# Block stack of mLSTM, attention, recurrent layers and gated feed-forward networks

A Trainium2 kernel in Tile, and a series of changes to it. Each change is traced through the code, then its result is given.

The kernel keeps the activations of 512 tokens in `self.x`, with split copies in `self.xh` and `self.xl`, and each weight product in `pre`, `ffn` and `out_part` is the three matmuls of `mm3` into one of eight PSUM banks. In `ffn` the first two weight blocks go through `pre`, and the pairs p = 1 to 10 use seven products per pair, in which four weight blocks q = 0 to 3 and four activation blocks are combined by sums before the matmuls and the products are combined after them. `fetch` streams raw weights into seven places, `weight` forms and splits the combinations, `product` multiplies and `after` adds the results up to `h[p]`. Normalisation work is queued as generators in `self.side`, which `tick` and `flush` advance. Dependencies between traced instructions, slots and semaphores are derived from the order in which the code writes the accesses.

## The inputs

The reference program's inputs, by name, type and shape:

~~~text
x: float32 [1, 512, 1024]
ffn_w_in: float32 [2, 2, 1024, 5632]
ffn_w_out: float32 [2, 2, 2816, 1024]
ln_g: float32 [2, 3, 1024]
ln_b: float32 [2, 3, 1024]
ml_w_in: float32 [1, 1024, 3088]
ml_gate_b: float32 [1, 16]
ml_norm_g: float32 [1, 1024]
ml_w_out: float32 [1, 1024, 1024]
at_w_in: float32 [1, 1024, 1536]
at_sink: float32 [1, 16]
at_w_out: float32 [1, 1024, 1024]
w_in_2: float32 [2, 1024, 3352]
w_out_2: float32 [2, 1024, 1024]
hg_lb_logits_2: float32 [2, 512]
hg_gnorm_2: float32 [2, 128]
q_gain_2: float32 [2, 64]
k_gain_2: float32 [2, 3, 64]
cmp_pe_k_2: float32 [2, 32, 64]
cmp_w1_k_2: float32 [2, 2048, 256]
cmp_w2_k_2: float32 [2, 256, 64]
cmp_pe_v_2: float32 [2, 32, 64]
cmp_w1_v_2: float32 [2, 2048, 256]
cmp_w2_v_2: float32 [2, 256, 64]
w_ffn_in_2: float32 [2, 1024, 5632]
w_ffn_out_2: float32 [2, 2816, 1024]
norm_mix_2: float32 [2, 1024]
norm_ffn_2: float32 [2, 1024]
~~~

## The kernel

This version passes the check below. Parts that the changes do not touch are left out, as marked.

~~~python
from collections import deque
from contextlib import ExitStack
import numpy as np
import concourse.bass as bass
import concourse.tile as tile
from concourse import mybir
F32 = mybir.dt.float32
F32R = mybir.dt.float32r
I32 = mybir.dt.int32
AF = mybir.ActivationFunctionType
OP = mybir.AluOpType
AX = mybir.AxisListType
PSUM = bass.MemoryType.PSUM
T = 512
D = 1024
KD = 8
NM = 22
ALPHA = (2 * 2) ** 0.25
LN_EPS = 1e-5
RMS_EPS = 1e-6
HA, HB, HT = slice(0, 256), slice(256, 512), slice(0, 512)
NEG = -1e30
NX, NK = 3, 4
LS = 3
T4 = 6
MC = 50.0
P0 = 0
FT = 2
PACE2, Y3 = 2.0, 1.0
MP, MF = 4, 3
AP, AF_, AK = 2, 3, 1
PACE = 2.0
SLOTS = [h for p in [(i, i + 4) for i in range(4)] + [(i + 8, i + 12) for i in range(4)] for h in p]
SLOPES = [float(np.exp2(np.float32(-8.0 * (h + 1) / 16))) for h in range(16)]
CONST = {}
# ... lines 36 to 42 left out
NC_CONST = _lay()
class Core:
    def __init__(self, ctx, tc, consts):
        self.tc, self.nc = tc, tc.nc
        nc = self.nc
        c = self.const = ctx.enter_context(tc.tile_pool(name="const", bufs=1))
        self.shared = ctx.enter_context(tc.tile_pool(name="b2", bufs=1))
        self.small = ctx.enter_context(tc.tile_pool(name="small", bufs=2))
        self.act = ctx.enter_context(tc.tile_pool(name="act", bufs=1))
        self.wraw = ctx.enter_context(tc.tile_pool(name="wraw", bufs=3))
        self.wsp = ctx.enter_context(tc.tile_pool(name="wsp", bufs=3))
        self.tmp = ctx.enter_context(tc.tile_pool(name="tmp", bufs=2))
        self.ps = ctx.enter_context(tc.tile_pool(name="ps", bufs=8, space=PSUM))
        self.fill(c, 32)
        self.x = [self.act.tile([128, T], F32, name=f"x{d}") for d in range(KD)]
        self.xh = [self.act.tile([128, T], F32R, name=f"xh{d}") for d in range(KD)]
        self.xl = [self.act.tile([128, T], F32R, name=f"xl{d}") for d in range(KD)]
        self.ident = c.tile([128, 128], F32, name="ident")
        ones = self.tmp.tile([128, T], F32, name="sq")[:, :128]
        nc.vector.memset(ones, 1.0)
        nc.gpsimd.affine_select(self.ident, ones, pattern=[[1, 128]], compare_op=OP.is_equal, fill=0.0, base=0,
                                channel_multiplier=-1)
        self.one1 = c.tile([128, 1], F32, name="one1")
        nc.vector.memset(self.one1, 1.0)
        self.mhalf = c.tile([128, 8], F32, name="mhalf")
        nc.vector.memset(self.mhalf, -0.5)
        self.onec = c.tile([128, 1], F32, name="onec")
        nc.vector.memset(self.onec, 1.0 / D)
        self.pivot = {}
        for n in (2, 4, 6):
            self.pivot[n] = c.tile([128, 1], F32, name=f"pivot{n}")
            nc.vector.memset(self.pivot[n], 1.0 / (128 * n))
        self.clock, self.side, self.ahead, self.behind = 0.0, [], [], None
        self.tv = self.ta = 0.0
        self.cc = c.tile([128, NC_CONST], F32, name="cc")
        self.consts = consts
    def fill(self, pool, n):
        pool.tile([128, n // 4], F32, name="fill")
    def later(self, gen, tag=None):
        self.side.append([self.clock, gen, tag])
        self.tick(0.0)
    def tick(self, cost):
        self.clock += cost
        for s in list(self.side):
            while s in self.side and s[0] <= self.clock:
                d = next(s[1], None)
                if d is None:
                    self.side.remove(s)
                else:
                    s[0] = self.clock + d
    def flush(self, *tags):
        while mine := [s for s in self.side if not tags or s[2] in tags]:
            s = min(mine, key=lambda s: s[0])
            if next(s[1], None) is None:
                self.side.remove(s)
    def v(self, n, after=0.0):
        self.tv = max(self.tv, after) + 0.07 + n / 960
        return self.tv + 0.1
    def a(self, n, after=0.0):
        self.ta = max(self.ta, after) + 0.2 + n / 1400
        return self.ta + 0.1
    def run(self, *gens):
        now = 0.0
        st = [[g, w, 0.0, None, 0.0] for g, w in gens]
        while st:
            ready = []
            for s in st:
                if s[3] is not None and s[3]():
                    s[2], s[3] = max(s[2], now), None
                if s[3] is None:
                    ready.append(s)
            if not ready:
                assert self.side
                self.flush()
                continue
            able = [s for s in ready if s[4] <= self.clock]
            if not able:
                self.tick(min(s[4] for s in ready) - self.clock + 1e-6)
                continue
            s = min(able, key=lambda s: s[2])
            now = max(now, s[2])
            r = next(s[0], None)
            if r is None:
                st.remove(s)
            elif callable(r):
                s[3] = r
            elif isinstance(r, tuple):
                s[4] = r[1]
            else:
                s[2] += r / s[1]
                self.tick(r)
    def load_consts(self):
        self.nc.sync.dma_start(self.cc, self.consts)
    def k(self, name, i=0, n=1):
        at, _ = CONST[name]
        return self.cc[:, at + i:at + i + n]
    def bank(self):
        return self.ps.tile([128, T], F32, name="b")
    def split(self, h, l, src, act=True):
        nc = self.nc
        if act:
            nc.scalar.activation(h, src, AF.Copy)
        else:
            nc.vector.tensor_copy(h, src)
        nc.vector.tensor_sub(l, src, h.bitcast(F32))
    def raw(self, src, n):
        if self.ahead:
            return self.ahead.pop()
        w = self.wraw.tile([128, 1024], F32, name="wr")
        self.nc.sync.dma_start(w[:, :n], src)
        return w
    def weights(self, src, n=1024, at=None):
# ... lines 155 to 163 left out
        else:
            h = self.wsp.tile([128, 1024], F32R, name="wh")
            l = self.wsp.tile([128, 1024], F32R, name="wl")
# ... lines 167 to 169 left out
        return h, l
    def mm3(self, out, w, k, xh, xl, start, stop):
        mm = self.nc.tensor.matmul
        wh, wl = w if k is None else (a[k // 4][:, k % 4 * 128:k % 4 * 128 + 128] if isinstance(a, tuple) else a[:, k * 128:(k + 1) * 128]
                  for a in w)
        mm(out, wh, xh, start=start, stop=False)
        mm(out, wh, xl, start=False, stop=False)
        mm(out, wl, xh, start=False, stop=stop)
    def load_x(self, xT, s):
        nc = self.nc
        for d in range(KD):
            nc.sync.dma_start(self.x[d][:, s], xT[:, d, s])
            self.split(self.xh[d][:, s], self.xl[d][:, s], self.x[d][:, s], act=d % 2 == 0)
    def pre(self, srcs, ats=(), then=None):
        ws = [self.weights(s, at=a) for s, a in zip(srcs, (None,) * (len(srcs) - len(ats)) + tuple(ats))]
        ps = [self.bank() for _ in srcs]
        if self.behind:
            self.behind()
            self.behind = None
        for s in (HA, HB):
            self.flush(s.start)
            if then:
                then(s)
            for k in range(KD):
                for w, p in zip(ws, ps):
                    self.mm3(p[:, s], w, k, self.xh[k][:, s], self.xl[k][:, s], k == 0, k == KD - 1)
                    self.tick(0.33)
        return ps
    def gemms(self, jobs):
        units = deque()
        for j in jobs:
            if j[0] == "a":
                units.append((j[1], 1024))
            else:
                units.extend((s, 2 * j[2]) for s in j[1])
        ready = deque()
        def nxt():
            while units and len(ready) < 2:
                ready.append(self.weights(*units.popleft()))
            return ready.popleft()
        for j in jobs:
            if j[0] == "a":
# ... lines 212 to 235 left out
    def ffn(self, w_in, w_out, half, post, tail=None, normed=False):
        nc, tc = self.nc, self.tc
        NP2 = NM // 2
        with tc.tile_pool(name="h", bufs=1) as hp:
            def wide(name, bufs=1, dt=F32R):
                return hp.tile([128, 1024], dt, name=name, bufs=bufs)
            h = [None] * NP2
            form, staged = {}, {}
            parts = {"b11": (0, HA), "b12": (0, HB), "b21": (4, HA), "b22": (4, HB)}
            def whole(s):
                for i, n in enumerate(parts):
                    k0, t = parts[n]
                    if normed and t is s:
                        staged[n] = wide(f"h{1 + i}", dt=F32)
                        for k in range(4):
                            nc.vector.tensor_add(staged[n][:, k * 256:k * 256 + 256], self.xh[k0 + k][:, t].bitcast(F32),
                                                 self.xl[k0 + k][:, t].bitcast(F32))
            def stage():
                sub, stt = nc.vector.tensor_sub, nc.vector.scalar_tensor_tensor
                if normed:
                    b = staged
                    o = {"t1": b["b11"], "t2": b["b22"], "t3": b["b12"], "t4": b["b21"]}
                    g = lambda n, k: b[n]
                    ks = (None,)
                else:
                    o = {f"t{i}": wide(f"h{i}", dt=F32) for i in range(1, 5)}
                    g = lambda n, k: self.x[parts[n][0] + k][:, parts[n][1]]
                    ks = range(4)
                q = lambda n, k: o[n] if k is None else o[n][:, k * 256:k * 256 + 256]
                def put(n):
                    form[n] = wide(n + "h"), wide(n + "l")
                    self.split(*form[n], o[n])
                for k in ks:
                    sub(q("t1", k), g("b11", k), g("b12", k))
                for k in ks:
                    sub(q("t3", k), g("b22", k), g("b12", k))
                for k in ks:
                    stt(q("t2", k), q("t1", k), -1.0, g("b22", k), op0=OP.mult, op1=OP.subtract)
                put("t2")
                for k in ks:
                    stt(q("t4", k), q("t2", k), -1.0, g("b21", k), op0=OP.mult, op1=OP.subtract)
                put("t3")
                put("t1")
                staged["t4"] = o["t4"]
            def moving(n, k):
                if n in ("p1", "p2"):
                    k, s = (k, HA) if n == "p1" else (k + 4, HA)
                elif n in ("p3", "p4"):
                    k, s = (k + 4, HB) if n == "p3" else (k, HB)
                else:
                    a, b = form[{"p5": "t1", "p6": "t2", "p7": "t3"}[n]]
                    return a[:, k * 256:k * 256 + 256], b[:, k * 256:k * 256 + 256]
                return self.xh[k][:, s], self.xl[k][:, s]
            loads = deque((p, q) for ps in [(1, 2)] + [(p,) for p in range(3, NP2)] for qs in ((0, 1), (2, 3))
                          for p in ps for q in qs)
            slots, raws, n = [None] * 7, {}, [0]
            def fetch():
                while loads:
                    i = n[0] % 7
                    if slots[i] is not None:
                        return
                    p, q = slots[i] = loads.popleft()
                    w = self.wraw.tile([128, 1024], F32, name="wr") if i < 3 else wide("er", 4, F32)
                    j, r = divmod(q, 2)
                    nc.sync.dma_start(w.rearrange("p (m c) -> p m c", m=2),
                                      w_in[2 * p:2 * p + 2, :, j, r * T:r * T + T].rearrange("m p c -> p m c"))
                    raws[p, q] = w
                    n[0] += 1
            def drop(*pq):
                slots[slots.index(pq)] = None
                raws.pop(pq)
                fetch()
            held = {}
            def weight(st):
                p, x = st
                g = lambda q: raws[p, q]
                if x == "p6":
                    held["s2", p] = wide("s2", dt=F32)
                    nc.vector.tensor_add(held["s2", p], g(0), g(3))
                elif x == "p5":
                    nc.vector.tensor_add(g(2), g(2), g(3))
                src = {"p1": lambda: g(0), "p2": lambda: g(1), "p6": lambda: held["s2", p], "p7": lambda: g(0),
                       "p5": lambda: g(2), "p3": lambda: g(1), "p4": lambda: g(3)}[x]()
                wh = self.wsp.tile([128, 1024], F32R, name="wh")
                wl = self.wsp.tile([128, 1024], F32R, name="wl")
                self.split(wh, wl, src)
                if x == "p2":
                    nc.vector.tensor_add(g(0), g(0), g(2))
                elif x == "p7":
                    nc.vector.tensor_add(g(1), g(1), held.pop(("s2", p)))
                q = {"p7": 0, "p5": 2, "p3": 1, "p4": 3}.get(x)
                if q is not None:
                    drop(p, q)
                return wh, wl
            P, A, G, V, U = {}, {}, {}, {}, {}
            def product(st, w):
                p, x = st
                P[x] = self.bank()
                for m in range(2):
                    for k in range(4):
                        wk = tuple(a[:, m * T + k * 128:m * T + k * 128 + 128] for a in w)
                        self.mm3(P[x][:, m * 256:m * 256 + 256], wk, None, *moving(x, k), k == 0, k == 3)
                        self.tick(0.36)
            def pairs(a):
                return a.rearrange("p (m t) -> p m t", m=2)
            def after(st):
                p, x = st
                add = nc.vector.tensor_add
                b = P.pop(x)
                if x == "p1":
                    A[p] = self.act.tile([128, T], F32, name="lns1") if p % 2 else hp.tile([128, T], F32, name="ua")
                    nc.scalar.activation(A[p], b, AF.Copy)
                elif x == "p2":
                    G[p] = hp.tile([128, T], F32, name="ga", bufs=2)
                    add(G[p], A[p], b)
                    nc.scalar.activation(G[p], G[p], AF.Silu)
                elif x == "p6":
                    add(A[p], A[p], b)
                elif x == "p7":
                    V[p] = hp.tile([128, T], F32, name="va")
                    add(V[p], A[p], b)
                elif x == "p5":
                    U[p] = self.act.tile([128, T], F32, name="lns2")
                    add(A[p], A[p], b)
                    add(U[p], V[p], b)
                elif x == "p3":
                    h[p] = wide(f"h{p}", dt=F32)
                    a, u = A.pop(p), U.pop(p)
                    add(a, a, b)
                    nc.scalar.activation(a, a, AF.Silu)
                    nc.vector.scalar_tensor_tensor(pairs(h[p])[:, :, HB], pairs(u), -half, pairs(a), op0=OP.mult,
                                                   op1=OP.mult)
                elif x == "p4":
                    v = V.pop(p)
                    add(v, v, b)
                    nc.vector.scalar_tensor_tensor(pairs(h[p])[:, :, HA], pairs(v), -half, pairs(G.pop(p)), op0=OP.mult,
                                                   op1=OP.mult)
            steps = [(p, x) for p in (1, 2) for x in ("p1", "p2")]
            steps += [(p, x) for p in (1, 2) for x in ("p6", "p7", "p5", "p3", "p4")]
            steps += [(p, x) for p in range(3, NP2) for x in ("p1", "p2", "p6", "p7", "p5", "p3", "p4")]
            ready = deque()
            def ahead(i, k):
                while len(ready) < k and i + len(ready) < len(steps):
                    ready.append(weight(steps[i + len(ready)]))
            def then(s):
                whole(s)
                if s is HB:
                    fetch()
                    ahead(0, 2)
                    stage()
            ats = [(wide(f"h{i}"), wide(f"h{i - 1}")) for i in (10, 8, 6)]
            ps = self.pre([w_in[m, :, j] for m in range(2) for j in range(2)], ats, then)
            for k in range(4):
                self.split(self.xh[k][:, HB], self.xl[k][:, HB], staged["t4"][:, k * 256:k * 256 + 256])
            hh, hl = [], []
            pair = wide("hh0"), wide("hl0")
            for m in range(2):
                sg = hp.tile([128, T], F32, name="ga", bufs=2)
                nc.scalar.activation(sg, ps[2 * m], AF.Silu)
                nc.vector.scalar_tensor_tensor(sg, ps[2 * m + 1], half, sg, op0=OP.mult, op1=OP.mult)
                for a, o in zip(pair, (hh, hl)):
                    o.append(a[:, m * T:m * T + T])
                self.split(hh[m], hl[m], sg)
            names = [None, "t2h", "t2l", "t3h", "t3l", "t1h", "t1l", "s2"] + ["er"] * 4
            def halves(k):
                while len(hh) <= k:
                    p = len(hh) // 2
                    a = [wide(n, 4 if n == "er" else 1) for n in (names[p], names[11] if p == 1 else f"h{p - 1}")]
                    self.split(*a, h[p])
                    for i, o in zip(a, (hh, hl)):
                        o.extend(i[:, m * T:m * T + T] for m in range(2))
            units = [(0, (i, min(i + 8, NM))) for i in (0, 8)]
            loaded = {}
            for i, st in enumerate(steps):
                ahead(i, 3)
                product(st, ready.popleft())
                after(st)
                if i == len(steps) - 3:
                    loaded[units[0]] = self.out_load(w_out, units[0])
                    halves(5)
                elif i == len(steps) - 2:
                    loaded[units[1]] = self.out_load(w_out, units[1])
                    halves(9)
            self.out_gemm(w_out, hh, hl, NM, post, tail or FT, loaded, halves)
    def out_gemm(self, w_out, hh, hl, nk, post, tail, loaded=None, need=None):
        self.run((self.out_head(w_out, hh, hl, nk, post, KD - tail, loaded, need), 1.0))
        self.out_tail(w_out, hh, hl, nk, post, tail)
    def out_part(self, o, u, w, hh, hl, s, first, last):
        k0, k1 = u[1]
        for k in range(k0, k1):
            self.mm3(o, w, k - k0, hh[k][:, s], hl[k][:, s], first and k == k0, last and k == k1 - 1)
            yield 0.65 * (s.stop - s.start) / T
    def out_load(self, w_out, u, at=None):
        d, (k0, k1) = u
        return self.weights(w_out[d, :, k0 * 128:k1 * 128], (k1 - k0) * 128, at)
    def out_done(self, d, p, post, head):
        self.nc.vector.scalar_tensor_tensor(self.x[d], self.x[d], post.scale, p, op0=OP.mult, op1=OP.add)
        post.early(self, d, head)
        if d == head - 1:
            self.later(post.mid(self, head), "mid")
    def out_head(self, w_out, hh, hl, nk, post, head, loaded=None, need=None):
        post.begin(self)
        seq = [(d, (i, min(i + 8, nk))) for d in range(head) for i in range(0, nk, 8)]
        held = loaded or {}
        for i, u in enumerate(seq):
            for v in seq[i:i + 2]:
                if v not in held:
                    held[v] = self.out_load(w_out, v)
            if i == len(seq) - 1:
                self.first_tail(w_out, nk, head)
            d, (k0, k1) = u
            if need:
                need(k1 - 1)
            if k0 == 0:
                p = self.bank()
            yield from self.out_part(p, u, held[u], hh, hl, HT, k0 == 0, k1 == nk)
            if k1 == nk:
                self.out_done(d, p, post, head)
    def out_early(self, w_out, hh, hl, nk, post, head, order, ready, start):
        post.begin(self)
        yield lambda: ready(start)
# ... lines 457 to 466 left out
    def first_tail(self, w_out, nk, head):
        u = head, (0, min(8, nk))
        self.held = {u: self.out_load(w_out, u)}
# ... lines 470 to 514 left out
class LN:
    scale = ALPHA
    final = False
    def __init__(self, c, i, then=None):
        self.g, self.b, self.then = c.k("ln_g", 8 * i, 8), c.k("ln_b", 8 * i, 8), then
    def begin(self, c):
        self.s1 = c.act.tile([128, T], F32, name="lns1")
        self.s2 = c.act.tile([128, T], F32, name="lns2")
# ... lines 523 to 540 left out
    def join(self, c, d, s, p):
        c.nc.vector.tensor_add(c.x[d][:, s], c.x[d][:, s], p)
        square(c, self.s2, d, s)
        c.nc.vector.tensor_add(self.s1[:, s], self.s1[:, s], c.x[d][:, s])
    def tail(self, c, s, head):
# ... lines 546 to 548 left out
        st = c.small.tile([128, 8], F32, name="lnst")
        nc.vector.tensor_copy(st[:, :2 * n], p[:, :2 * n])
        v = c.small.tile([128, 4], F32, name="lnv")
# ... lines 552 to 554 left out
        r = c.small.tile([128, 8], F32, name="lnr")
# ... lines 556 to 577 left out
def square(c, acc, d, s):
# ... lines 579 to 581 left out
    else:
        q = c.tmp.tile([128, T], F32, name="sq")
        nc.scalar.activation(q[:, s], c.x[d][:, s], AF.Square)
        nc.vector.tensor_add(acc[:, s], acc[:, s], q[:, s])
class RMS:
    scale = 1.0
    final = False
    def __init__(self, gain):
        self.g = gain
    def begin(self, c):
        self.s2 = c.act.tile([128, T], F32, name="lns2")
    def early(self, c, d, head):
        square(c, self.s2, d, HT)
    def mid(self, c, head):
        yield 0.0
    def join(self, c, d, s, p):
        c.nc.vector.tensor_add(c.x[d][:, s], c.x[d][:, s], p)
        square(c, self.s2, d, s)
    def tail(self, c, s, head):
# ... lines 601 to 603 left out
        v = c.small.tile([128, 4], F32, name="lnv")
        nc.vector.tensor_scalar(v[:, :n], p[:, :n], RMS_EPS, None, op0=OP.add)
        r = c.small.tile([128, 8], F32, name="lnr")
# ... lines 607 to 610 left out
        for d in range(KD):
            t = c.tmp.tile([128, T], F32, name="sq")
# ... lines 613 to 620 left out
    def __init__(self, out):
        self.out = out
    def begin(self, c):
        pass
    def early(self, c, d, head):
        c.nc.sync.dma_start(self.out[:, d], c.x[d])
    def mid(self, c, head):
        yield 0.0
    def join(self, c, d, s, p):
        c.nc.vector.tensor_add(c.x[d][:, s], c.x[d][:, s], p)
        c.nc.sync.dma_start(self.out[:, d, s], c.x[d][:, s])
    def tail(self, c, s, head):
        yield 0.0
CFG = {'pre': 'c0 hq1 hf1 hf0', 'jobs': 'nq c1 hq0 hi kk hq2 hf2 hg0 vv hq3 hf3 hg1 hg2 hg3', 'seq': 4, 'gw': 42.0, 'nw': 62.0, 'hw': 32.4, 'hs': 'c', 'ns': 'hi', 'lags': (0, 1, 5, 7), 'lim': (5, 8, 1), 'lim0': (3, 2, 4), 'early': 3, 'ew': 20.0, 'eo': (0, 4, 6, 2, 1, 5, 3, 7), 'dve': 0, 'alt': 1, 'rq': 3.0, 'rk': 2.0, 'cd': 4.0}
PAIRS = [(s, j) for j in range(4) for s in range(j + 1)]
IDX = {p: i for i, p in enumerate(PAIRS)}
def mlstm(c, w_gate, w_qk, w_v, w_o, w_out, post):
    nc, tc = c.nc, c.tc
    R = 36
    with ExitStack() as ctx:
        P = ctx.enter_context(tc.tile_pool(name="ml", bufs=1))
        S = ctx.enter_context(tc.tile_pool(name="mls", bufs=1))
        hh, hl = [None] * KD, [None] * KD
        qk = [P.tile([128, T], F32, name=f"qk{i}") for i in range(8)]
        v = [S.tile([128, 4, 257], F32, name=f"v{t}") for t in range(4)]
        nM = P.tile([128, T], F32R, name="nM")
        nc.gpsimd.memset(nM.bitcast(F32), 0.0)
        c.fill(S, 1776)
        sel = S.tile([128, R], F32R, name="sel")
        nc.vector.tensor_add(sel, c.ident[:, :R], c.ident[:, 64:64 + R])
        UT = S.tile([128, 10, R], F32, name="UT")
        em = S.tile([128, 4, R], F32, name="em")
# ... lines 653 to 656 left out
            def f(p):
                nc.scalar.activation(qk[i], p, AF.Copy)
                done.add(f"qk{i}")
# ... lines 660 to 670 left out
        with tc.tile_pool(name="mlg", bufs=1) as G:
            order = [0, 4, 1, 5, 2, 6, 3, 7]
            ats = [tuple(tuple(P.tile([128, T], F32R, name=f"{x}{m + i}") for i in (0, 2)) for x in ("mh", "ml"))
                   for m in (1, 5)][:max(MP - 3, 0)]
            pre = c.pre([w_gate] + [w_qk[i] for i in order[:MP - 1]], ats)
            z = G.tile([128, T], F32, name="z")
# ... lines 677 to 679 left out
            lg = G.tile([128, T], F32, name="lg")
# ... lines 681 to 684 left out
            ig = G.tile([R, T], F32, name="ig")
            lf = G.tile([R, T], F32, name="lf")
# ... lines 687 to 690 left out
            keep = G.tile([R, T], F32, name="keep")
            nc.vector.memset(keep, 1.0)
            nc.vector.memset(keep.rearrange("p (b t) -> p b t", b=4)[:, :, 0:1], 0.0)
            F = G.tile([R, T], F32, name="F")
            nc.vector.tensor_tensor_scan(F, keep, lf, 0.0, op0=OP.mult, op1=OP.add)
            UU = G.tile([R, 10, 128], F32, name="UU")
            M = G.tile([R, T], F32, name="M")
            mo = G.tile([R, T], F32, name="mo")
# ... lines 699 to 708 left out
            Un = G.tile([R, 10, 128], F32, name="Un")
            mn = G.tile([R, T], F32, name="mn")
            nc.vector.tensor_copy(Un[0:32], UU[0:32])
            nc.vector.tensor_copy(Un[32:36], UU[32:36, :, ::-1])
            nm = G.tile([R, T], F32, name="nm")
# ... lines 714 to 727 left out
        W = ctx.enter_context(tc.tile_pool(name="mlw", bufs=2))
        sig = {}
        def put_o(m):
            def f(p):
                sig[m] = W.tile([128, T], F32, name="so", bufs=4)
# ... lines 733 to 735 left out
        def core():
            last = None
            for h in range(4):
# ... lines 739 to 741 left out
                for d in range(2):
# ... lines 743 to 745 left out
                    b = W.tile([128, T], F32, name=f"nb{d}")
# ... lines 747 to 749 left out
                PW = {}
                for s in range(4):
                    p = c.bank()
                    nc.tensor.matmul(p, k[:, s * 128:(s + 1) * 128], q, start=True, stop=True)
                    for d in range(2):
                        js = range(s, 4) if d == 0 else range(0, s + 1)
                        E = W.tile([128, T], F32, name="E")
# ... lines 757 to 766 left out
                        w = W.tile([128, len(js) * 128], F32, name=f"PW{d}{s}")
# ... lines 768 to 772 left out
                H = W.tile([128, 4, 256], F32, name="H")
                for j in range(4):
                    sl = slice(j * 128, (j + 1) * 128)
                    hj = H[:, j]
                    for d in range(2):
# ... lines 778 to 783 left out
                        den = W.tile([128, 1], F32, name="den")
# ... lines 785 to 793 left out
                    st = W.tile([128, 6], F32, name="st")
                    nc.vector.bn_stats(st, hj)
                    mv = W.tile([128, 2], F32, name="mv")
                    nc.vector.bn_aggr(mv, st)
                    rr = W.tile([128, 2], F32, name="rr")
# ... lines 799 to 804 left out
        def finish(h, H):
            for i in range(2):
# ... lines 807 to 813 left out
                hh[m] = P.tile([128, T], F32R, name=f"mh{m}" if i else f"qk{h}")
                hl[m] = P.tile([128, T], F32R, name=f"ml{m}" if i else f"qk{4 + h}")
# ... lines 816 to 862 left out
def attn(c, w_q, w_k, w_v, w_out, post):
    nc, tc = c.nc, c.tc
    with ExitStack() as ctx:
        P = ctx.enter_context(tc.tile_pool(name="at", bufs=1))
        S = ctx.enter_context(tc.tile_pool(name="ats", bufs=1))
        W = ctx.enter_context(tc.tile_pool(name="atw", bufs=4))
        c.fill(S, 960)
        dist = S.tile([128, 384], F32, name="dist")
        far = S.tile([128, 384], F32, name="far")
        nc.gpsimd.iota(far, pattern=[[-1, 384]], base=128, channel_multiplier=1, allow_small_or_imprecise_dtypes=True)
        sink = c.k("sink", 0, 16)
        nsink = S.tile([128, 16], F32, name="nsink")
        kh = P.tile([128, 4, T], F32R, name="kh")
        kl = P.tile([128, 4, T], F32R, name="kl")
        q = [P.tile([128, 2, T], F32R, name=f"q{i}") for i in range(8)]
        v = [P.tile([128, 256], F32, name=f"v{t}") for t in range(4)]
# ... lines 879 to 894 left out
        def put_v(ps):
            for t in range(4):
                nc.scalar.activation(v[t], ps[t][:, :256], AF.Copy)
# ... lines 898 to 907 left out
        U, O = {}, {}
        per = {}
        def rng(n):
            b0, b1 = max(n - 1, 0), min(n + 2, 4)
            return b0, b1 - b0, (b0 - n + 1) * 128
        def put_bias(i):
            for s in (2 * i, 2 * i + 1):
                bias[s] = W.tile([128, 384], F32, name="bias")
                nc.gpsimd.tensor_scalar(bias[s], dist, SLOPES[SLOTS[s]], None, op0=OP.mult)
        def scores(it, t):
# ... lines 918 to 924 left out
            if hf == 0:
                per[i, n] = [W.tile([128, 2], F32, name=x) for x in ("nm", "sm", "es")]
# ... lines 927 to 931 left out
            sc = W.tile([128, 384], F32, name="sc", bufs=8)
# ... lines 933 to 952 left out
        def turn(it, t):
# ... lines 954 to 959 left out
            PT = W.tile([128, 384], F32, name="PT")
# ... lines 961 to 1002 left out
class Block2:
    def __init__(self, ctx, c):
        self.c = c
        self.P = c.shared
    def setup(self, S):
        c, P = self.c, self.P
        nc = c.nc
        yield 12.0
        one = S.tile([128, 128], F32, name="one")
        zero = S.tile([128, 128], F32, name="zero")
        nc.vector.memset(one, 1.0)
        nc.vector.memset(zero, 0.0)
        self.causal = P.tile([128, T], F32, name="causal")
        nc.vector.memset(self.causal[:, :384], 0.0)
        nc.gpsimd.affine_select(self.causal[:, 384:], zero, pattern=[[-1, 128]], compare_op=OP.is_ge, fill=-NEG, base=0,
                                channel_multiplier=1)
        yield 2.0
        self.cmb = P.tile([128, 4, 32], F32, name="cmb")
        nc.vector.memset(self.cmb, -NEG)
        nc.gpsimd.affine_select(self.cmb[:, :, :31], zero[:, :124].rearrange("p (a b) -> p a b", a=4),
                                pattern=[[128, 4], [-16, 31]], compare_op=OP.is_ge, fill=-NEG, base=-31,
                                channel_multiplier=1)
        self.cm1 = P.tile([128, 32], F32, name="cm1")
        nc.gpsimd.affine_select(self.cm1, one[:, :32], pattern=[[-16, 32]], compare_op=OP.is_ge, fill=0.0,
                                base=-31, channel_multiplier=1)
        self.masks = {}
        for m in (1, 2, 4, 8, 16, 32, 64):
            yield 2.0
            a = 64 // m
            f = S.tile([128, a, m], F32, name=f"f{m}")
            src = one[:, :64].rearrange("p (a m) -> p a m", m=m)
            nc.gpsimd.affine_select(f, src, pattern=[[-2 * m, a], [0, m]], compare_op=OP.is_ge, fill=0.0, base=0,
                                    channel_multiplier=1)
            nc.gpsimd.affine_select(f, f, pattern=[[2 * m, a], [0, m]], compare_op=OP.is_ge, fill=0.0, base=m - 1,
                                    channel_multiplier=-1)
            k = P.tile([128, a, m], I32, name=f"m{m}")
            nc.vector.tensor_copy(k, f)
            self.masks[m] = k
        yield 2.0
        lg = c.k("lb", 0, 8).rearrange("p (l h) -> p l h", l=2)
        e = S.tile([128, 2, 4], F32, name="e")
        mx = S.tile([128, 4], F32, name="mx")
        nc.vector.tensor_max(mx, lg[:, 0], lg[:, 1])
        nc.vector.tensor_sub(e[:, 0], lg[:, 0], mx)
        nc.vector.tensor_sub(e[:, 1], lg[:, 1], mx)
        nc.scalar.activation(e, e, AF.Exp)
        nc.vector.tensor_add(mx, e[:, 0], e[:, 1])
        nc.vector.reciprocal(mx, mx)
        nc.vector.tensor_mul(e[:, 0], e[:, 0], mx)
        nc.vector.tensor_mul(e[:, 1], e[:, 1], mx)
        self.lb = P.tile([128, 4], F32, name="lb")
        self.lb1 = P.tile([128, 4], F32, name="lb1")
        nc.vector.tensor_add(self.lb, e[:, 0], e[:, 1])
        nc.vector.tensor_sub(self.lb, self.lb, e[:, 0])
        nc.vector.tensor_scalar(self.lb1, self.lb, -1.0, 1.0, op0=OP.mult, op1=OP.add)
    def layer(self, l, w, post):
        c = self.c
        nc, tc = c.nc, c.tc
        with ExitStack() as ctx:
            P = ctx.enter_context(tc.tile_pool(name="nm", bufs=1))
            W = ctx.enter_context(tc.tile_pool(name="nw", bufs=3))
            Z = ctx.enter_context(tc.tile_pool(name="nz", bufs=7))
            Y = ctx.enter_context(tc.tile_pool(name="ny", bufs=1))
            hh, hl = [None] * KD, [None] * KD
            F = [P.tile([128, T], F32, name=f"F{h}") for h in range(4)]
            Q = [P.tile([128, T], F32, name=f"Q{h}") for h in range(4)]
            K = [P.tile([128, T], F32, name=f"K{h}") for h in range(4)]
            Qs = P.tile([128, 4, 2, T], F32R, name="Qs")
            X = P.tile([128, 2, 16, 64], F32, name="Kh")
            nc.vector.memset(X.rearrange("p v i (g n) -> p (v i g) n", n=32)[:, :, 31:32], 0.0)
            V = []
            GT = self.P.tile([128, 4, 24], F32, name="GT")
            PcT = []
            KcS = self.P.tile([128, 2, 32], F32, name="KcS")
            vcd = self.P.tile([128, 2, 64], F32, name="vcd")
            w2 = c.k("w2", 0, 512).rearrange("p (l v m n) -> p l v m n", l=2, v=2, m=2)[:, l]
            pe = c.k("pe", 0, 128).rearrange("p (l v n) -> p l v n", l=2, v=2)[:, l]
            rt = c.tmp.tile([128, T], F32, name="sq")
# ... lines 1081 to 1084 left out
            HV = []
            CK, SK = P.tile([128, 2, 4, 2, 64], F32, name="V").rearrange("p a t b c -> a p t b c")
            CQ, SQ = P.tile([128, 4, 4, 64], F32, name="PcT").rearrange("p a t c -> a p t c")[:2]
            CC = Y.tile([31, 64], F32, name="CC")
            SC = Y.tile([31, 64], F32, name="SC")
            done = set()
            def rope(src, C, S, scale):
                R, a, b, _ = src.shape
                n = a * b
                sq = W.tile([128, T], F32, name="PT")[:R, :64 * n].rearrange("p (a b c) -> p a b c", a=a, b=b)
                nc.scalar.activation(sq, src, AF.Square)
                ss = Y.tile([128, 16], F32, name="rss", bufs=3)[:R]
# ... lines 1097 to 1102 left out
                out = c.tmp.tile([128, T], F32, name="sq")[:R, :64 * n]
# ... lines 1104 to 1122 left out
                def f(p):
                    nc.scalar.activation(Q[h], p, AF.Silu)
                    done.add(f"hq{h}")
                return f
            def put_hi(ps):
                for t in range(4):
                    HV.append(P.tile([128, 4, 128], F32, name=f"hv{t}"))
                    nc.scalar.activation(HV[t], ps[t].rearrange("p (a b) -> p a b", a=4), AF.Copy)
                done.add("hi")
            KS = []
            def put_kk(ps):
                KS.extend(P.tile([128, 2, 2, T], F32R, name=x) for x in ("Kh", "Kl"))
# ... lines 1135 to 1155 left out
            def put_nq(ps):
                raw = P.tile([128, 4, T], F32, name="Kl")
# ... lines 1158 to 1178 left out
            def put_vv(ps):
                c.flush("rope")
                Vt = P.tile([128, 4, 2, 2, 64], F32, name="V")
                PcT.append(P.tile([128, 4, 2, 128], F32, name="PcT"))
# ... lines 1183 to 1198 left out
            def compressed(ph):
                hid = W.tile([128, T], F32, name="PT")[:, :256]
# ... lines 1201 to 1205 left out
                hT = W.tile([128, T], F32, name="PT")[:, :256].rearrange("p (a b) -> p a b", a=2)
# ... lines 1207 to 1240 left out
            def tokens(src, at):
                n = src[:, at - at % 16:at - at % 16 + 31 * 16].rearrange("p (n i two) -> p i n two", i=8, two=2)
                return n[..., at % 2]
            def levels(hs):
                AT, X1, X2, at = {}, {}, {}, {}
                for h in hs:
# ... lines 1247 to 1251 left out
                    AT[h] = W.tile([128, T], F32, name="AT", bufs=2)
# ... lines 1253 to 1259 left out
                while m < 128:
                    a = 64 // m
                    for h in hs:
# ... lines 1263 to 1276 left out
                        if m == 1:
                            tn = W.tile([128, 256], F32, name="tot", bufs=2)
# ... lines 1279 to 1285 left out
                for h in hs:
# ... lines 1287 to 1291 left out
                    X1[h] = W.tile([128, 256], F32, name="X1", bufs=2)
# ... lines 1293 to 1298 left out
                for h in hs:
# ... lines 1300 to 1304 left out
                    X2[h] = W.tile([128, T], F32, name="X2", bufs=2)
# ... lines 1306 to 1309 left out
                O = {}
                for h in hs:
                    yield "at", at[h]
                    A, B, E = AT.pop(h), X1.pop(h), X2.pop(h)
# ... lines 1314 to 1324 left out
                    sq = c.tmp.tile([128, T], F32, name="sq")
                    nc.scalar.activation(sq, p, AF.Square)
                    ss = Y.tile([128, 16], F32, name="rss", bufs=3)
# ... lines 1328 to 1330 left out
                    O[h] = W.tile([128, T], F32, name="X2", bufs=2)
# ... lines 1332 to 1334 left out
                for h in hs:
# ... lines 1336 to 1342 left out
                    hh[h] = P.tile([128, T], F32R, name=f"K{h}")
                    hl[h] = P.tile([128, T], F32R, name=f"Q{h}")
# ... lines 1345 to 1348 left out
            G = {}
            def put_hg(h):
                def f(p):
                    G[h] = P.tile([128, T], F32, name=f"F{h}")
# ... lines 1353 to 1359 left out
            def cmp_scores():
                sT = []
                for g in range(2):
# ... lines 1363 to 1365 left out
                    sT.append(Z.tile([128, T], F32, name="sc"))
                    nc.scalar.activation(sT[g], p, AF.Copy)
                    yield 2.0
                for n in range(4):
# ... lines 1370 to 1372 left out
                    e = Z.tile([128, T], F32, name="sc")[:, :256].rearrange("p (a k) -> p a k", a=8)
                    nc.vector.tensor_add(e, pt[:, :256].rearrange("p (a k) -> p a k", a=8),
                                         self.cmb[:, n, None, :].to_broadcast([128, 8, 32]))
                    mx = Y.tile([128, 8], F32, name="cmx", bufs=2)
# ... lines 1377 to 1393 left out
            def scores(it, t):
                i, n, u = it
                b, g = divmod(u, 2)
                N = (n + 1) * 128
                if g == 0:
                    per[i, n, b] = [Y.tile([128, 2], F32, name=x, bufs=4) for x in ("nm", "sm")]
# ... lines 1400 to 1403 left out
                sc = Z.tile([128, T], F32, name="sc")
# ... lines 1405 to 1411 left out
            def scale(it, t):
# ... lines 1413 to 1416 left out
                N = (n + 1) * 128
# ... lines 1418 to 1424 left out
            def turn(it, t):
# ... lines 1426 to 1430 left out
                PT = W.tile([128, T], F32, name="PT")
                N = (n + 1) * 128
# ... lines 1433 to 1439 left out
            def values(it, t):
# ... lines 1441 to 1447 left out
                PT = [U.pop((i, n, 2 * b + e)) for e in range(2)]
# ... lines 1449 to 1456 left out
                if n + u == 6:
                    hh[4 + i], hl[4 + i] = Qs[:, i, 0], Qs[:, i, 1]
                    c.split(hh[4 + i], hl[4 + i], O.pop(i))
                    c.v(T, c.a(T, c.clock + pe))
                    done.add(f"o{4 + i}")
                return pe, t
            put = {"c": put_c, "hf": put_f, "hq": put_hq, "hg": put_hg}
            first_, todo = CFG["pre"].split(), CFG["jobs"].split()
            if not l:
                more = [x for x in todo if x not in ("nq", "kk", "vv", "hi")][:P0]
                first_ += more
                todo = [x for x in todo if x not in more]
            spare = P.tile([128, 2, 2, T], F32R, name="Kl")
            ats = [tuple(tuple(a[:, i, j] for j in range(2)) for i in (m, m + 1)) for a, m in ((Qs, 0), (Qs, 2), (spare, 0))]
            ps = c.pre([w[x[:-1]][int(x[-1])] for x in first_], ats[:max(len(first_) - 3, 0)])
            def table(C, S, g, co, si, shape):
                g1, g2 = g[..., :32], g[..., 32:]
                if len(shape) == 3:
                    g1, g2 = (a[:, None, :].to_broadcast(shape) for a in (g1, g2))
                nc.vector.tensor_mul(C[..., :32], co, g1)
                nc.vector.tensor_mul(C[..., 32:], co, g2)
                nc.vector.scalar_tensor_tensor(S[..., :32], si, -1.0, g2, op0=OP.mult, op1=OP.mult)
                nc.vector.tensor_mul(S[..., 32:], si, g1)
# ... lines 1480 to 1482 left out
            table(CC, SC, kg[:31, 0], c.k("ccos", 0, 32)[:31], c.k("csin", 0, 32)[:31], [31, 32])
            for x, p in zip(first_, ps):
                put[x[:-1]](int(x[-1]))(p)
            items = [(i, n, u) for i in range(4) for n in range(4) for u in range(4)]
            def first():
                if not did:
                    did.append(1)
                    yield lambda: {"c0", "c1"} <= done
                    yield "at", c.clock + CFG['cd']
# ... lines 1492 to 1522 left out
def program(tc, d, out):
    with ExitStack() as ctx:
        c = Core(ctx, tc, d["consts"])
        nc = tc.nc
        w0 = c.raw(d["w_in"][0][0, :, 0], 1024)
        c.ahead.append(w0)
        c.load_x(d["xT"], HA)
        def behind():
            c.load_x(d["xT"], HB)
            c.load_consts()
        c.behind = behind
        b2 = Block2(ctx, c)
        with tc.tile_pool(name="b2t", bufs=1) as S:
            c.fill(S, 1216)
            c.later(b2.setup(S), "setup")
            c.ffn(d["w_in"][0], d["w_out"][0], 0.5, LN(c, 0))
            c.flush("setup")
        mlstm(c, d["ml_gate"], d["ml_qk"], d["ml_v"], d["ml_o"], d["ml_out"], LN(c, 1))
        c.ffn(d["w_in"][1], d["w_out"][1], 0.5, LN(c, 2))
        c.ffn(d["w_in"][2], d["w_out"][2], 0.5, LN(c, 3))
        attn(c, d["at_q"], d["at_k"], d["at_v"], d["at_out"], LN(c, 4))
        c.ffn(d["w_in"][3], d["w_out"][3], 0.5, LN(c, 5, RMS(c.k("mix_g", 0, 8))), T4)
        for l in range(2):
            w = {n: d["b_" + n][l] for n in ("hf", "hq", "hg", "c", "hi", "nq", "kk", "vv", "w1", "out", "rope")}
            b2.layer(l, w, RMS(c.k("ffn_g", 8 * l, 8)))
            c.ffn(d["b_win"][l], d["b_wout"][l], 1.0, Out(out) if l else RMS(c.k("mix_g", 8, 8)), normed=True)
def _ct(a, n=128):
    K, N = a.shape
    return np.ascontiguousarray(a.reshape(K // 128, 128, N // n, n).transpose(2, 1, 0, 3)).reshape(N // n, 128, -1)
def _rt(a, n):
    K, N = a.shape
    return np.ascontiguousarray(a.reshape(K // 256, 2, 128, N // n, n).transpose(3, 0, 2, 1, 4)).reshape(
        N // n, K // 256, 128, 2 * n)
def _vec(a):
    return np.ascontiguousarray(a.reshape(-1, 128).T)
def _bc(a):
    return np.broadcast_to(a.reshape(1, -1), (128, a.size))
# ... lines 1560 to 1567 left out
def pack(I):
    I = {k: np.asarray(v) for k, v in I.items()}
# ... lines 1570 to 1572 left out
    def put(name, a, rows=128):
        at, n = CONST[name]
        cc[:rows, at:at + n] = a
# ... lines 1576 to 1598 left out
    d["consts"] = cc
    def w_in(a):
        n = a.shape[0]
        return np.ascontiguousarray(a.reshape(n, KD, 128, 2, NM, 128).transpose(0, 4, 2, 3, 1, 5)).reshape(
            n, NM, 128, 2, 1024)
    def w_out(a):
        n = a.shape[0]
        return np.ascontiguousarray(a.reshape(n, NM, 128, KD, 128).transpose(0, 3, 2, 1, 4)).reshape(
            n, KD, 128, NM * 128)
# ... lines 1608 to 1640 left out
def kernel(**inputs):
# ... lines 1642 to 1645 left out
    d = {n: nc.dram_tensor(n, a.shape, mybir.dt.from_np(a.dtype), kind="ExternalInput").ap()
         for n, a in arrays.items()}
    out = nc.dram_tensor("out", (128, KD, T), F32, kind="ExternalOutput").ap()
# ... lines 1649 to 1654 left out
~~~

## The check

Each version is built for the chip and then run in the instruction-level simulator with its race detector on. The run must end, and the outputs must be finite and agree with the reference within bounds. A version can fail by a data race (a PSUM bank conflict among them), a semaphore race, a deadlock, NaN or inf, wrong values, a read of memory that it has not written, or a refusal by the build. The simulator fills memory that was never written with NaN and refuses most reads of bytes that still belong to an earlier tile. Tile gives a tile its slot at its first write; tiles of one tag take their slots in the order in which the code first writes them, while other ready work may be reordered; a deadlock over slots is found when the kernel is built.

## Change 1, to the kernel above

~~~diff
--- before.py
+++ after.py
@@ -312,8 +312,6 @@
                 if x == "p6":
                     held["s2", p] = wide("s2", dt=F32)
                     nc.vector.tensor_add(held["s2", p], g(0), g(3))
-                elif x == "p5":
-                    nc.vector.tensor_add(g(2), g(2), g(3))
                 src = {"p1": lambda: g(0), "p2": lambda: g(1), "p6": lambda: held["s2", p], "p7": lambda: g(0),
                        "p5": lambda: g(2), "p3": lambda: g(1), "p4": lambda: g(3)}[x]()
                 wh = self.wsp.tile([128, 1024], F32R, name="wh")
~~~

The change removes the branch of `weight` that, at step "p5", adds `g(3)` into `g(2)` in place before the split into `wh` and `wl`. Two things are to be checked: whether `drop(p, 2)` still follows the last read of `raws[p, 2]`, and whether `g(2)` holds at "p5" the weight combination that `after` needs for `A[p]` and `U[p]`.

`fetch` stores block q of pair p in `raws[p, q]`. `g(2)` is read at "p2", in `nc.vector.tensor_add(g(0), g(0), g(2))`, and at "p5", by `self.split(wh, wl, src)`. `drop(p, 2)` is called at "p5" after that split, and no later step of the pair names `g(2)`. The slot is given up in the right place.

Write b0 to b3 for the four blocks. After "p2" `g(0)` is b0+b2, `held["s2", p]` at "p6" is b0+b2+b3, and `g(1)` after "p7" is b1+b0+b2+b3. The fifth combination must be b2+b3, multiplied by `form["t1"]`, which is b11-b12. No remaining line adds `g(3)` to `g(2)`, so the split at "p5" takes b2 alone.

`after` puts this product into both `add(A[p], A[p], b)` and `add(U[p], V[p], b)`. Both lack b3·(b11-b12). They form the gate and the factor of `h[p]` in columns `HB`, for p = 1 to 10 in each of the six calls of `ffn`. The output is finite and wrong.

Verdict: it gives wrong values.

Result: the version gave wrong values.

~~~text
output 0 (1, 512, 1024): relative error 1.163e+00 (under 2e-2 is asked for); farthest at (0, 311, 494): 10.524290084838867 for -2.063666582107544
~~~

## Change 2, to the kernel above

~~~diff
--- before.py
+++ after.py
@@ -49,8 +49,10 @@
         self.shared = ctx.enter_context(tc.tile_pool(name="b2", bufs=1))
         self.small = ctx.enter_context(tc.tile_pool(name="small", bufs=2))
         self.act = ctx.enter_context(tc.tile_pool(name="act", bufs=1))
+        self.fill(ctx.enter_context(tc.tile_pool(name="fill0", bufs=1)), 192)
         self.wraw = ctx.enter_context(tc.tile_pool(name="wraw", bufs=3))
         self.wsp = ctx.enter_context(tc.tile_pool(name="wsp", bufs=3))
+        self.fill(ctx.enter_context(tc.tile_pool(name="fill1", bufs=1)), 64)
         self.tmp = ctx.enter_context(tc.tile_pool(name="tmp", bufs=2))
         self.ps = ctx.enter_context(tc.tile_pool(name="ps", bufs=8, space=PSUM))
         self.fill(c, 32)
@@ -385,17 +387,22 @@
                     stage()
             ats = [(wide(f"h{i}"), wide(f"h{i - 1}")) for i in (10, 8, 6)]
             ps = self.pre([w_in[m, :, j] for m in range(2) for j in range(2)], ats, then)
-            for k in range(4):
-                self.split(self.xh[k][:, HB], self.xl[k][:, HB], staged["t4"][:, k * 256:k * 256 + 256])
-            hh, hl = [], []
+            hh, hl, first = [], [], []
             pair = wide("hh0"), wide("hl0")
-            for m in range(2):
-                sg = hp.tile([128, T], F32, name="ga", bufs=2)
-                nc.scalar.activation(sg, ps[2 * m], AF.Silu)
-                nc.vector.scalar_tensor_tensor(sg, ps[2 * m + 1], half, sg, op0=OP.mult, op1=OP.mult)
-                for a, o in zip(pair, (hh, hl)):
-                    o.append(a[:, m * T:m * T + T])
-                self.split(hh[m], hl[m], sg)
+            def plain(i):
+                if i == 1:
+                    for m in range(2):
+                        first.append(hp.tile([128, T], F32, name="ga", bufs=2))
+                        nc.scalar.activation(first[m], ps[2 * m], AF.Silu)
+                        nc.vector.scalar_tensor_tensor(first[m], ps[2 * m + 1], half, first[m], op0=OP.mult, op1=OP.mult)
+                elif i == 2:
+                    for m in range(2):
+                        for a, o in zip(pair, (hh, hl)):
+                            o.append(a[:, m * T:m * T + T])
+                        self.split(hh[m], hl[m], first[m])
+                elif i == 5:
+                    for k in range(4):
+                        self.split(self.xh[k][:, HB], self.xl[k][:, HB], staged["t4"][:, k * 256:k * 256 + 256])
             names = [None, "t2h", "t2l", "t3h", "t3l", "t1h", "t1l", "s2"] + ["er"] * 4
             def halves(k):
                 while len(hh) <= k:
@@ -409,6 +416,7 @@
             for i, st in enumerate(steps):
                 ahead(i, 3)
                 product(st, ready.popleft())
+                plain(i)
                 after(st)
                 if i == len(steps) - 3:
                     loaded[units[0]] = self.out_load(w_out, units[0])
@@ -1533,7 +1541,7 @@
         c.behind = behind
         b2 = Block2(ctx, c)
         with tc.tile_pool(name="b2t", bufs=1) as S:
-            c.fill(S, 1216)
+            c.fill(S, 960)
             c.later(b2.setup(S), "setup")
             c.ffn(d["w_in"][0], d["w_out"][0], 0.5, LN(c, 0))
             c.flush("setup")
~~~

The change moves the work on the first two blocks and the `staged["t4"]` split from after `pre` into `plain(i)`, called in each step between `product` and `after`, and adjusts the fills. Two things are to be checked: whether the two `ga` slots can serve `first` and `G[1]` in the order of their first writes, and whether `xh` and `xl` hold `t4` in columns `HB` before "p4" reads them.

Tag `ga` has `bufs=2`. The first writes come in the order `first[0]`, `first[1]` in `plain(1)`, then `G[1]` in `after` of step 1 and `G[2]` at step 3. The last readers of `first[m]` are the two halves of `self.split(hh[m], hl[m], first[m])` in `plain(2)`, written after the `G[1]` addition. That split needs only `first[m]` and the separate tags `hh0` and `hl0`, nothing from `G[1]`. The addition waits for a slot, the split goes ahead as ready work, and the slots pass to `G[1]` and `G[2]`. Their last reads are at steps 8 and 13; `G[3]` starts at step 15.

`plain(5)` splits `staged["t4"]` into `xh[0..3]` and `xl[0..3]`, columns `HB`. The first "p4" is step 8, so its matmuls are traced after the write. Steps 0 to 7 read columns `HA`, `form`, or for "p3" `xh[4..7]`. `staged["t4"]` lies under `h4`, or `h3` when normed, tags next written at steps 26 and 19.

The fills add 192+64 bytes, and `b2t`, open during the first `ffn`, gives back 1216-960 = 256 there.

Verdict: it passes the check.

Result: the version passed the check.

## Change 3, to the kernel above

~~~diff
--- before.py
+++ after.py
@@ -188,8 +188,8 @@
             self.behind = None
         for s in (HA, HB):
             self.flush(s.start)
-            if then:
-                then(s)
+            if then and s is HB:
+                then()
             for k in range(KD):
                 for w, p in zip(ws, ps):
                     self.mm3(p[:, s], w, k, self.xh[k][:, s], self.xl[k][:, s], k == 0, k == KD - 1)
@@ -289,6 +289,11 @@
             loads = deque((p, q) for ps in [(1, 2)] + [(p,) for p in range(3, NP2)] for qs in ((0, 1), (2, 3))
                           for p in ps for q in qs)
             slots, raws, n = [None] * 7, {}, [0]
+            def pairs(a):
+                return a.rearrange("p (m t) -> p m t", m=2)
+            def source(p, q):
+                j, r = divmod(q, 2)
+                return w_in[2 * p:2 * p + 2, :, j, r * T:r * T + T].rearrange("m p c -> p m c")
             def fetch():
                 while loads:
                     i = n[0] % 7
@@ -296,9 +301,9 @@
                         return
                     p, q = slots[i] = loads.popleft()
                     w = self.wraw.tile([128, 1024], F32, name="wr") if i < 3 else wide("er", 4, F32)
-                    j, r = divmod(q, 2)
-                    nc.sync.dma_start(w.rearrange("p (m c) -> p m c", m=2),
-                                      w_in[2 * p:2 * p + 2, :, j, r * T:r * T + T].rearrange("m p c -> p m c"))
+                    nc.sync.dma_start(pairs(w), source(p, q))
+                    if q == 2:
+                        nc.gpsimd.dma_start(pairs(w), source(p, 3), accum_op=OP.add)
                     raws[p, q] = w
                     n[0] += 1
             def drop(*pq):
@@ -312,15 +317,13 @@
                 if x == "p6":
                     held["s2", p] = wide("s2", dt=F32)
                     nc.vector.tensor_add(held["s2", p], g(0), g(3))
-                elif x == "p5":
-                    nc.vector.tensor_add(g(2), g(2), g(3))
                 src = {"p1": lambda: g(0), "p2": lambda: g(1), "p6": lambda: held["s2", p], "p7": lambda: g(0),
                        "p5": lambda: g(2), "p3": lambda: g(1), "p4": lambda: g(3)}[x]()
                 wh = self.wsp.tile([128, 1024], F32R, name="wh")
                 wl = self.wsp.tile([128, 1024], F32R, name="wl")
                 self.split(wh, wl, src)
-                if x == "p2":
-                    nc.vector.tensor_add(g(0), g(0), g(2))
+                if x == "p1":
+                    nc.gpsimd.dma_start(pairs(g(0)), source(p, 2), accum_op=OP.add)
                 elif x == "p7":
                     nc.vector.tensor_add(g(1), g(1), held.pop(("s2", p)))
                 q = {"p7": 0, "p5": 2, "p3": 1, "p4": 3}.get(x)
@@ -336,8 +339,6 @@
                         wk = tuple(a[:, m * T + k * 128:m * T + k * 128 + 128] for a in w)
                         self.mm3(P[x][:, m * 256:m * 256 + 256], wk, None, *moving(x, k), k == 0, k == 3)
                         self.tick(0.36)
-            def pairs(a):
-                return a.rearrange("p (m t) -> p m t", m=2)
             def after(st):
                 p, x = st
                 add = nc.vector.tensor_add
@@ -377,13 +378,13 @@
             def ahead(i, k):
                 while len(ready) < k and i + len(ready) < len(steps):
                     ready.append(weight(steps[i + len(ready)]))
-            def then(s):
-                whole(s)
-                if s is HB:
-                    fetch()
-                    ahead(0, 2)
-                    stage()
+            def then():
+                fetch()
+                ahead(0, 2)
+                whole(HB)
+                stage()
             ats = [(wide(f"h{i}"), wide(f"h{i - 1}")) for i in (10, 8, 6)]
+            whole(HA)
             ps = self.pre([w_in[m, :, j] for m in range(2) for j in range(2)], ats, then)
             for k in range(4):
                 self.split(self.xh[k][:, HB], self.xl[k][:, HB], staged["t4"][:, k * 256:k * 256 + 256])
~~~

The change replaces two vector additions on raw weights with accumulating DMAs on `nc.gpsimd`, and moves `whole(HA)` ahead of `pre` and `whole(HB)` after `ahead(0, 2)`. Two things are to be checked: whether `g(0)` and `g(2)` hold the block sums each later step needs when it reads them, and whether `xh` and `xl` columns `HA` are written before `whole(HA)` reads them.

Name the blocks b0 to b3. `fetch` loads b2 and accumulates `source(p, 3)`, so `g(2)` is b2+b3. After the "p1" split a second DMA accumulates `source(p, 2)` from DRAM, so `g(0)` becomes b0+b2. Then "p6" forms b0+b2+b3, "p7" splits b0+b2 and "p5" splits b2+b3. Load, accumulation and readers touch one tile in code order, and semaphores follow that order. The Trainium skill's page "DMA: Bandwidth & Descriptors" places accumulation on GpSimd, as here. The weights are right.

With `normed=True`, `whole(HA)` adds `xh` and `xl`, columns `HA`, into `staged["b11"]` and `staged["b21"]`. Normalisation is queued work, and `pre` closes it with `self.flush(s.start)`, tag 0 for `HA`, before its own reads of these columns. `whole(HA)` now stands before the call of `pre`, hence before that flush.

Writes emitted by the flush are traced after the reads, so the reads of those parts take what the preceding block left. `stage` forms t4 from a partly old `staged["b21"]`, while `moving` gives "p1" and "p2" the new columns. The products no longer combine, and the values are wrong.

Verdict: it gives wrong values.

Result: the version gave wrong values.

~~~text
output 0 (1, 512, 1024): relative error 3.266e-01 (under 2e-2 is asked for); farthest at (0, 176, 257): 0.38902586698532104 for -2.9508678913116455
~~~

## Change 4, on top of change 2

~~~diff
--- before.py
+++ after.py
@@ -413,17 +413,18 @@
                         o.extend(i[:, m * T:m * T + T] for m in range(2))
             units = [(0, (i, min(i + 8, NM))) for i in (0, 8)]
             loaded = {}
-            for i, st in enumerate(steps):
-                ahead(i, 3)
-                product(st, ready.popleft())
-                plain(i)
-                after(st)
-                if i == len(steps) - 3:
-                    loaded[units[0]] = self.out_load(w_out, units[0])
-                    halves(5)
-                elif i == len(steps) - 2:
-                    loaded[units[1]] = self.out_load(w_out, units[1])
-                    halves(9)
+            with tc.manual_schedule(engines={mybir.EngineType.PE, mybir.EngineType.DVE}):
+                for i, st in enumerate(steps):
+                    ahead(i, 3)
+                    product(st, ready.popleft())
+                    plain(i)
+                    after(st)
+                    if i == len(steps) - 3:
+                        loaded[units[0]] = self.out_load(w_out, units[0])
+                        halves(5)
+                    elif i == len(steps) - 2:
+                        loaded[units[1]] = self.out_load(w_out, units[1])
+                        halves(9)
             self.out_gemm(w_out, hh, hl, NM, post, tail or FT, loaded, halves)
     def out_gemm(self, w_out, hh, hl, nk, post, tail, loaded=None, need=None):
         self.run((self.out_head(w_out, hh, hl, nk, post, KD - tail, loaded, need), 1.0))
~~~

The change wraps the loop over `steps` in `tc.manual_schedule` for the PE and DVE engines, leaving the loop body as it was. Two things are to be checked: whether each `wh` and `wl` written through `ahead(i, 3)` finds a slot released by earlier matmuls, and whether a `ga` slot can be released before the DVE reaches the addition that first writes `G[1]`.

`wsp` has three slots each for `wh` and `wl`. `ahead(i, 3)` adds only the weight of step i+2, because `ready` still holds those of i and i+1. It takes the slot of step i-1, whose matmuls are written in `product` one iteration earlier; at i = 0 the slot is that of the first weight of `pre`. PE reaches those matmuls without this weight, so this place holds.

Tag `ga` has two slots. `plain(1)` gives them to `first[0]` and `first[1]`. Next, `after` of step 1 issues `add(G[p], A[p], b)` on the DVE, the first write of a third tile. The slots are freed after `self.split(hh[m], hl[m], first[m])` in `plain(2)`, whose `nc.vector.tensor_sub` reads `first[m]` on the DVE.

In the version it starts from, that subtraction could go ahead of the waiting addition. Inside `tc.manual_schedule` the DVE keeps the written order. The addition waits for a `ga` slot, the slot waits for the subtraction, and the subtraction waits behind the addition. The ACT half alone frees nothing. The build finds the deadlock.

Verdict: it deadlocks.

Result: the version deadlocked.

~~~text
DeadlockException: Deadlock detected!
Tile KcS_27258 (needed by I-28026, InstMemset from kernel.py::1232) is waiting for a slot of tag 'KcS' (without tag= or offset=, a tile's tag is its name) of pool 'b2' (bufs=1); all of that tag's slots are held by KcS_20001.
Tile wr_622 (needed by I-623, InstDMACopy from kernel.py::302) is waiting for a slot of tag 'wr' (without tag= or offset=, a tile's tag is its name) of pool 'wraw' (bufs=3); all of that tag's slots are held by wr_309, wr_311, wr_313.
Tile er_880 (needed by I-881, InstDMACopy from kernel.py::302) is waiting for a slot of tag 'er' (without tag= or offset=, a tile's tag is its name) of pool 'h' (bufs=4); all of that tag's slots are held by er_315, er_317, er_319, er_321.
[cut]
~~~

## Change 5, on top of change 2

~~~diff
--- before.py
+++ after.py
@@ -1476,7 +1476,7 @@
                 todo = [x for x in todo if x not in more]
             spare = P.tile([128, 2, 2, T], F32R, name="Kl")
             ats = [tuple(tuple(a[:, i, j] for j in range(2)) for i in (m, m + 1)) for a, m in ((Qs, 0), (Qs, 2), (spare, 0))]
-            ps = c.pre([w[x[:-1]][int(x[-1])] for x in first_], ats[:max(len(first_) - 3, 0)])
+            ps = c.pre([w[x[:-1]][int(x[-1])] for x in first_], ats[:max(len(first_) - 1, 0)])
             def table(C, S, g, co, si, shape):
                 g1, g2 = g[..., :32], g[..., 32:]
                 if len(shape) == 3:
~~~

The change raises the number of `ats` places given to `pre` in `layer` from `len(first_) - 3` to `len(first_) - 1`, so more split weights go to `Qs` and `spare`. Two things are to be checked: whether `spare` gives up the `Kl` slot before `raw` in `put_nq` needs it, and whether the weights in `Qs` stay intact until the matmuls of `pre` have read them.

`CFG["pre"]` names four weights and `P0` is 0, so `ats[:3]` passes all three places. `pre` pads with one `None`: c0 stays in `wsp`, hq1 goes to `Qs` rows 0 and 1, hf1 to `Qs` rows 2 and 3, hf0 to `spare`. `spare` is 2·2·512·4 = 8192 bytes under tag `Kl`, as is `raw` in `put_nq`. Its last readers are the matmuls of `pre`, which need nothing from `put_nq`. The name `nq` stands in `CFG["jobs"]`, not in `CFG["pre"]`, so `raw` is first written after `spare`. The single slot passes on when the last of those matmuls is done, and no circle arises.

Within `pre` the weight list is complete before the loop over `HA` and `HB`. `mm3` picks `a[k // 4]` from each tuple, the form already used for `Qs` rows 0 and 1. The two `Qs` places are disjoint, and `spare` is another tile. The printed writer of `Qs`, the split in `values`, belongs to `items`, built after `pre` returned, so its write is ordered behind the reads. Each product receives its own weight.

Verdict: it passes the check.

Result: the version passed the check.

## Change 6, to the kernel above

~~~diff
--- before.py
+++ after.py
@@ -188,8 +188,8 @@
             self.behind = None
         for s in (HA, HB):
             self.flush(s.start)
-            if then:
-                then(s)
+            if then and s is HB:
+                then()
             for k in range(KD):
                 for w, p in zip(ws, ps):
                     self.mm3(p[:, s], w, k, self.xh[k][:, s], self.xl[k][:, s], k == 0, k == KD - 1)
@@ -289,6 +289,11 @@
             loads = deque((p, q) for ps in [(1, 2)] + [(p,) for p in range(3, NP2)] for qs in ((0, 1), (2, 3))
                           for p in ps for q in qs)
             slots, raws, n = [None] * 7, {}, [0]
+            def pairs(a):
+                return a.rearrange("p (m t) -> p m t", m=2)
+            def source(p, q):
+                j, r = divmod(q, 2)
+                return w_in[2 * p:2 * p + 2, :, j, r * T:r * T + T].rearrange("m p c -> p m c")
             def fetch():
                 while loads:
                     i = n[0] % 7
@@ -312,15 +317,13 @@
                 if x == "p6":
                     held["s2", p] = wide("s2", dt=F32)
                     nc.vector.tensor_add(held["s2", p], g(0), g(3))
-                elif x == "p5":
-                    nc.vector.tensor_add(g(2), g(2), g(3))
                 src = {"p1": lambda: g(0), "p2": lambda: g(1), "p6": lambda: held["s2", p], "p7": lambda: g(0),
                        "p5": lambda: g(2), "p3": lambda: g(1), "p4": lambda: g(3)}[x]()
                 wh = self.wsp.tile([128, 1024], F32R, name="wh")
                 wl = self.wsp.tile([128, 1024], F32R, name="wl")
                 self.split(wh, wl, src)
-                if x == "p2":
-                    nc.vector.tensor_add(g(0), g(0), g(2))
+                if x == "p1":
+                    nc.gpsimd.dma_start(pairs(g(0)), source(p, 2), accum_op=OP.add)
                 elif x == "p7":
                     nc.vector.tensor_add(g(1), g(1), held.pop(("s2", p)))
                 q = {"p7": 0, "p5": 2, "p3": 1, "p4": 3}.get(x)
@@ -336,8 +339,6 @@
                         wk = tuple(a[:, m * T + k * 128:m * T + k * 128 + 128] for a in w)
                         self.mm3(P[x][:, m * 256:m * 256 + 256], wk, None, *moving(x, k), k == 0, k == 3)
                         self.tick(0.36)
-            def pairs(a):
-                return a.rearrange("p (m t) -> p m t", m=2)
             def after(st):
                 p, x = st
                 add = nc.vector.tensor_add
@@ -377,13 +378,13 @@
             def ahead(i, k):
                 while len(ready) < k and i + len(ready) < len(steps):
                     ready.append(weight(steps[i + len(ready)]))
-            def then(s):
-                whole(s)
-                if s is HB:
-                    fetch()
-                    ahead(0, 2)
-                    stage()
+            def then():
+                fetch()
+                ahead(0, 2)
+                whole(HB)
+                stage()
             ats = [(wide(f"h{i}"), wide(f"h{i - 1}")) for i in (10, 8, 6)]
+            whole(HA)
             ps = self.pre([w_in[m, :, j] for m in range(2) for j in range(2)], ats, then)
             for k in range(4):
                 self.split(self.xh[k][:, HB], self.xl[k][:, HB], staged["t4"][:, k * 256:k * 256 + 256])
~~~

The change replaces the addition of `g(2)` into `g(0)` with an accumulating DMA after the "p1" split, removes the addition at "p5", and moves the `whole` calls. Two things are to be checked: whether the accumulation into `g(0)` falls between the "p1" split and the reads at "p6" and "p7", and whether `g(2)` holds the sum of blocks 2 and 3 at "p5".

At "p1" `weight` splits `g(0)` and then issues `nc.gpsimd.dma_start(pairs(g(0)), source(p, 2), accum_op=OP.add)`. The split reads the tile before this write in code order, and "p6" and "p7" read it in later steps. Dependencies on the tile keep that order, so both find b0+b2, with b0 to b3 the four blocks. `held["s2", p]` is b0+b2+b3, as needed.

`fetch` loads `raws[p, 2]` with block 2 only, and the accumulation at "p1" takes its source from DRAM and writes `g(0)`. No line left adds block 3 to `g(2)`. The split at "p5" therefore gives b2 where b2+b3 is needed. `after` adds the product to `A[p]` and `U[p]`, so both miss b3·(b11-b12), and `h[p]` is wrong in columns `HB`.

A second fault lies in `whole(HA)`: it reads `xh` and `xl` before the `self.flush(s.start)` of `pre` completes queued normalisation. It acts only with `normed=True`, first in the fifth call of `ffn`. The missing block already spoils the first call.

Verdict: it gives wrong values.

Result: the version gave wrong values.

~~~text
output 0 (1, 512, 1024): relative error 1.176e+00 (under 2e-2 is asked for); farthest at (0, 435, 413): -11.150358200073242 for 2.045717477798462
~~~

## Change 7, to the kernel above

~~~diff
--- before.py
+++ after.py
@@ -188,8 +188,8 @@
             self.behind = None
         for s in (HA, HB):
             self.flush(s.start)
-            if then:
-                then(s)
+            if then and s is HB:
+                then()
             for k in range(KD):
                 for w, p in zip(ws, ps):
                     self.mm3(p[:, s], w, k, self.xh[k][:, s], self.xl[k][:, s], k == 0, k == KD - 1)
@@ -289,6 +289,11 @@
             loads = deque((p, q) for ps in [(1, 2)] + [(p,) for p in range(3, NP2)] for qs in ((0, 1), (2, 3))
                           for p in ps for q in qs)
             slots, raws, n = [None] * 7, {}, [0]
+            def pairs(a):
+                return a.rearrange("p (m t) -> p m t", m=2)
+            def source(p, q):
+                j, r = divmod(q, 2)
+                return w_in[2 * p:2 * p + 2, :, j, r * T:r * T + T].rearrange("m p c -> p m c")
             def fetch():
                 while loads:
                     i = n[0] % 7
@@ -296,9 +301,9 @@
                         return
                     p, q = slots[i] = loads.popleft()
                     w = self.wraw.tile([128, 1024], F32, name="wr") if i < 3 else wide("er", 4, F32)
-                    j, r = divmod(q, 2)
-                    nc.sync.dma_start(w.rearrange("p (m c) -> p m c", m=2),
-                                      w_in[2 * p:2 * p + 2, :, j, r * T:r * T + T].rearrange("m p c -> p m c"))
+                    nc.sync.dma_start(pairs(w), source(p, q))
+                    if q == 2:
+                        nc.gpsimd.dma_start(pairs(w), source(p, 3), accum_op=OP.add)
                     raws[p, q] = w
                     n[0] += 1
             def drop(*pq):
@@ -312,8 +317,6 @@
                 if x == "p6":
                     held["s2", p] = wide("s2", dt=F32)
                     nc.vector.tensor_add(held["s2", p], g(0), g(3))
-                elif x == "p5":
-                    nc.vector.tensor_add(g(2), g(2), g(3))
                 src = {"p1": lambda: g(0), "p2": lambda: g(1), "p6": lambda: held["s2", p], "p7": lambda: g(0),
                        "p5": lambda: g(2), "p3": lambda: g(1), "p4": lambda: g(3)}[x]()
                 wh = self.wsp.tile([128, 1024], F32R, name="wh")
@@ -336,8 +339,6 @@
                         wk = tuple(a[:, m * T + k * 128:m * T + k * 128 + 128] for a in w)
                         self.mm3(P[x][:, m * 256:m * 256 + 256], wk, None, *moving(x, k), k == 0, k == 3)
                         self.tick(0.36)
-            def pairs(a):
-                return a.rearrange("p (m t) -> p m t", m=2)
             def after(st):
                 p, x = st
                 add = nc.vector.tensor_add
@@ -377,13 +378,13 @@
             def ahead(i, k):
                 while len(ready) < k and i + len(ready) < len(steps):
                     ready.append(weight(steps[i + len(ready)]))
-            def then(s):
-                whole(s)
-                if s is HB:
-                    fetch()
-                    ahead(0, 2)
-                    stage()
+            def then():
+                fetch()
+                ahead(0, 2)
+                whole(HB)
+                stage()
             ats = [(wide(f"h{i}"), wide(f"h{i - 1}")) for i in (10, 8, 6)]
+            whole(HA)
             ps = self.pre([w_in[m, :, j] for m in range(2) for j in range(2)], ats, then)
             for k in range(4):
                 self.split(self.xh[k][:, HB], self.xl[k][:, HB], staged["t4"][:, k * 256:k * 256 + 256])
~~~

The change makes `fetch` accumulate block 3 into the tile of block 2 by a DMA on `nc.gpsimd`, removes the addition at "p5", and moves the `whole` calls. Two things are to be checked: whether `g(0)` holds the sum of blocks 0 and 2 after the addition at "p2", and whether the accumulation into `g(2)` lands after its load and before its first reader.

At "p2" `weight` still runs `nc.vector.tensor_add(g(0), g(0), g(2))`. By then `fetch` has issued a load of block 2 and an accumulation of `source(p, 3)` into that tile, so `g(2)` is b2+b3. The addition leaves b0+b2+b3 in `g(0)`, where b0+b2 is needed. At "p6" `g(3)` is added again, giving b0+b2+2·b3, and "p7" carries this excess into `g(1)`.

The excess does not cancel. The "p6" product gains b3·t2, with t2 = b12-b11-b22, and the "p7" product gains b3·t3, with t3 = b22-b12. `V[p]` is thus off by -b3·b11. With the "p3" product, which gains b3·b22, `A[p]` is off by b3·(b12-b11).

The accumulation is written after the load and before every reader of the same tile, so its order holds and "p5" gets b2+b3. A second fault, `whole(HA)` reading before `self.flush(s.start)`, acts only with `normed=True`, first in the fifth `ffn`. The doubled block spoils the first, and the output is wrong.

Verdict: it gives wrong values.

Result: the version gave wrong values.

~~~text
output 0 (1, 512, 1024): relative error 1.036e+00 (under 2e-2 is asked for); farthest at (0, 475, 1023): 8.792295455932617 for -0.6363547444343567
~~~
